# A change to a kernel

A Trainium2 kernel in Tile. Each change is traced through the code before it is run; then its result is given, and at the end why.

## The inputs

From the reference program:

~~~python
D_MODEL = 1024
BATCH = 1
SEQ = 512
DEPTH = 1
DEC_BATCH = 8
DEC_SEQ = 8
PAST_LEN = 4096
PAGE_SIZE = 128
N_META = 16
CHUNK = 64
CONV_W = 4
RMS_EPS = 1e-6
GDN_HEADS = 4
GDN_DK = 128
GDN_DV = 128
GDN_WIDTH = GDN_HEADS * GDN_DV
GDN_CONV_DIM = GDN_HEADS * (2 * GDN_DK + GDN_DV)
MLSTM_HEADS = 4
MLSTM_DK = 128
MLSTM_DV = 128
MLSTM_WIDTH = MLSTM_HEADS * MLSTM_DV
MLSTM_CONV_DIM = 2 * MLSTM_HEADS * MLSTM_DK
IN_SPLITS = (GDN_HEADS * GDN_DK, GDN_HEADS * GDN_DK, GDN_HEADS * GDN_DV, GDN_HEADS, GDN_HEADS, GDN_HEADS * GDN_DV,
             MLSTM_HEADS * MLSTM_DK, MLSTM_HEADS * MLSTM_DK, MLSTM_HEADS * MLSTM_DV, MLSTM_HEADS, MLSTM_HEADS, MLSTM_HEADS * MLSTM_DV,
             D_MODEL, D_MODEL)
N_IN = 2 * (GDN_HEADS * (2 * GDN_DK + 2 * GDN_DV + 2)) + 2 * D_MODEL
PEER_HEADS = 8
N_KEYS = 128
N_EXPERTS = N_KEYS * N_KEYS
PEER_TOPK = 16
PEER_DQ = 256
KEY_HALF = PEER_DQ // 2
PEER_BLOCK = 128
kernel_name = 'hybrid_gdn_mlstm_peer_step'
~~~

The reference program's inputs, by name, type and shape:

~~~text
x_prompt: float32 [1, 512, 1024]
x_sample: float32 [8, 8, 1024]
state_gdn_S: float32 [1, 8, 4, 128, 128]
state_gdn_conv: float32 [1, 8, 3, 1536]
state_mlstm_C: float32 [1, 8, 4, 128, 128]
state_mlstm_n: float32 [1, 8, 4, 128]
state_mlstm_m: float32 [1, 8, 4]
state_mlstm_conv: float32 [1, 8, 3, 1024]
meta_tokens: float32 [16, 1024]
norm_mix: float32 [1, 1024]
w_in: float32 [1, 1024, 6160]
conv_gdn: float32 [1, 4, 1536]
gdn_a_log: float32 [1, 4]
gdn_dt_bias: float32 [1, 4]
gdn_out_norm: float32 [1, 128]
conv_mlstm: float32 [1, 4, 1024]
mlstm_i_bias: float32 [1, 4]
mlstm_f_bias: float32 [1, 4]
mlstm_out_norm: float32 [1, 4, 128]
w_branch: float32 [1, 1024, 1024]
w_out: float32 [1, 1024, 1024]
norm_ffn: float32 [1, 1024]
peer_w_query: float32 [1, 1024, 2048]
peer_sub_keys: float32 [1, 8, 2, 128, 128]
peer_u: float32 [1, 16384, 1024]
peer_v: float32 [1, 16384, 1024]
norm_final: float32 [1024]
~~~

## The kernel

This version passes the check below. Parts that the changes do not touch are left out, as marked.

~~~python
from collections import deque
from contextlib import ExitStack
import numpy as np
import concourse.bass as bass
import concourse.tile as tile
from concourse import mybir
F32 = mybir.dt.float32
F32R = mybir.dt.float32r
BF = mybir.dt.bfloat16
F16 = mybir.dt.float16
I32 = mybir.dt.int32
U32 = mybir.dt.uint32
# ... lines 13 to 18 left out
P = 128
D = 1024
KC = D // P
NMETA = 16
LP = 528
NB, LS = 8, 8
T = LP + NB * LS
HT = T // 2
H = 4
DK = 128
BLK = [(0, 16), (16, 128), (144, 128), (272, 128), (400, 128), (528, 64)]
NBL = len(BLK)
EPS = 1e-6
NEG = -1e30
SC = DK ** -0.5
EXT = 3 + LP + NB * (LS + 3)
NT = T - NMETA
PH = 8
NK = 128
TOPK = 16
SEG = [(256, NT - 256), (0, 256)]
NX = 64
XG = P // NX
XK = PH * TOPK // XG
NROW = 2 * (PH * TOPK + XK)
# ... lines 44 to 50 stand in the diff
NCAND = 8 * TOPK + 8
JG = 8
WB = 4
KEEP = 16
OLD = 11
GL = 16
NP = NK // 2
HALF, SCAT = 4.17, 0.9
WL, MUL = 1.14, 0.95
GU, GV = 1.2, 1.22
GQ0, GQ1, GQ2, GTAIL = 1.35, 2.3, 1.8, 10
def consts():
    s = np.arange(P)[:, None]
    c = np.arange(P)[None, :]
    f = {}
    f["ident"] = np.eye(P)
    f["ones"] = np.ones((P, P))
    f["iota"] = np.broadcast_to(np.arange(P)[None, :], (P, P))
    f["maskp"] = np.where(s <= c, 0.0, NEG)
    smp = (s // LS == c // LS) & (s <= c)
# ... lines 71 to 73 left out
    f["blks"] = ((s // LS == c // LS) & (s < 64) & (c < 64)) * 1.0
# ... lines 75 to 84 left out
    for k, v in f.items():
        cols[k] = (o, v.shape[1])
        o += v.shape[1]
# ... lines 88 to 105 left out
class Net:
    def __init__(self, tc, I, O, dbg=None):
        self.tc, self.nc, self.I, self.O, self.dbg = tc, tc.nc, I, O, dbg or {}
        self.Sg = self.Cm = None
    def pool(self, name, bufs=1, **kw):
        return self.tc.tile_pool(name=name, bufs=bufs, **kw)
    def split(self, hi, lo, src, eng=None):
        self.last_hi = self.nc.scalar.activation(hi, src, AF.Copy)
        self.last_lo = (eng or self.nc.vector).tensor_sub(lo, src, hi.bitcast(F32))
    def mm3(self, out, wh, wl, xh, xl, start, stop):
        mm = self.nc.tensor.matmul
        mm(out, wh, xh, start=start, stop=False)
        mm(out, wh, xl, start=False, stop=False)
        self.last_mm = mm(out, wl, xh, start=False, stop=stop)
    def weights(self, src, n=KC, lo=None, pool=None):
        nc = self.nc
        raw = self.wraw.tile([P, n, P], F32, name="wr", tag="wr")
        self.last_raw = nc.sync.dma_start(raw, src)
# ... lines 124 to 127 left out
    def rsqrt(self, v, work, tags=("rsq", "rst"), behind=None, **kw):
        nc = self.nc
        r = work.tile(list(v.shape), F32, name="rsq", tag=tags[0], **kw)
        t = work.tile(list(v.shape), F32, name="rst", tag=tags[1], **kw)
        root = nc.scalar.activation(r, v, AF.Sqrt)
        if behind is not None:
            self.after(root, behind)
# ... lines 135 to 137 left out
        nc.vector.tensor_scalar(t, t, -0.5, 1.5, op0=ALU.mult, op1=ALU.add)
        nc.vector.tensor_mul(v, r, t)
    def rms_row(self, src, n, ps, pss, work):
        nc = self.nc
        row = ps.tile([1, 512], F32, name="rmsrow", tag="rmsbc")
        for k in range(KC):
            self.rms_add(row[:, :n], src[k], k, work)
        col = pss.tile([P, 8], F32, name="rmscol", tag="rmscol")
        t = ps.tile([P, 512], F32, name="rmsbc", tag="rmsbc")
        return self.rms_end(row[:, :n], n, col, t, work)
    def rms_add(self, row, src, k, work, bufs=2):
        nc = self.nc
        if k == 0:
            self.sqs = q = work.tile(list(src.shape), F32, name="rmssum", tag="rmssum", bufs=1)
        else:
            q = work.tile(list(src.shape), F32, name="rmssq", tag="rmssq", bufs=bufs)
        nc.scalar.activation(q, src, AF.Square)
# ... lines 155 to 157 left out
        if k >= n:
            self.last_mm = nc.tensor.matmul(row, self.c("ones")[:, :1], q if k > n else self.sqs, start=k == n, stop=k == KC - 1)
    def rms_end(self, row, n, col, t, work):
# ... lines 161 to 163 left out
        rw = work.tile([1, n], F32, name="rmsrw", tag="rmsrw")
# ... lines 165 to 169 left out
        return self.rms_cols(col, t, [min(P, n - b * P) for b in range(nb)], work)
    def rms_cols(self, col, t, ws, work):
        nc = self.nc
        nb = len(ws)
        r = work.tile([P, nb], F32, name="rmsr")
        nf = sum(w == P for w in ws)
        if nf < nb:
            nc.vector.memset(r, 1.0)
            w = ws[nf]
            nc.vector.tensor_scalar(r[:w, nf:], col[:w, nf:], 1.0 / D, EPS, op0=ALU.mult, op1=ALU.add)
        nc.vector.tensor_scalar(r[:, :nf], col[:, :nf], 1.0 / D, EPS, op0=ALU.mult, op1=ALU.add)
        self.rsqrt(r, work)
        for b, w in enumerate(ws):
            nc.tensor.matmul(t[:, b * P:b * P + w], r[:w, b:b + 1].to_broadcast([w, P]), self.c("ident")[:w, :w],
# ... lines 184 to 191 left out
    def build(self):
        tc, nc, I, O = self.tc, self.nc, self.I, self.O
        self.right = ExitStack()
        with self.pool("const") as cp, self.pool("wraw", 3) as self.wraw, self.pool("whl", 2) as self.whl, \
# ... lines 196 to 200 left out
            self.yd = self.dp.tile([P, KC, ND], F32, name="yd")
            with self.pool("const1") as c1, self.pool("xn") as self.xp:
                self.cst = c1.tile([P, CST.shape[1] - C0], F32, name="cst")
                self.lvl = c1.tile([P, LVL.shape[1]], U8, name="lvl")
                self.par = c1.tile([P, NPAR - PAR0], F32, name="par")
                self.mixers()
            with self.pool("y") as yp:
                self.xt = [yp.tile([P, D], F32, name=f"xt{x}") for x in range(2)]
                self.yt = [yp.tile([P, D], F32, name=f"yt{x}") for x in range(2)]
                self.gi = [yp.tile([P, 3, n], I32, name=f"gi{x}") for x, n in enumerate((PH * TOPK, XK))]
                self.ga = [yp.tile([P, n], F32, name=f"ga{x}") for x, n in enumerate((PH * TOPK, XK))]
                with self.pool("x2") as xp:
                    self.x2h = [xp.tile([P, NT], F32R, name=f"x2h{k}") for k in range(KC)]
                    self.x2l = [xp.tile([P, NT], F32R, name=f"x2l{k}") for k in range(KC)]
                    self.merge()
                    self.scored()
                    self.first = len(nc.cur_bb.bb.instructions)
                    self.hidden()
                self.experts()
                self.right.close()
                self.in_order(self.first)
    def in_order(self, first):
        last = {}
        for i in self.nc.cur_bb.bb.instructions[first:]:
# ... lines 225 to 232 left out
    def first_chunks(self):
        nc, I = self.nc, self.I
# ... lines 235 to 237 left out
        with self.pool("nin", 1) as wp, self.pool("ninw", 3) as w2:
            one = wp.tile([P, 1], F32, name="one")
            nc.vector.memset(one, 1.0)
            nc.scalar.activation(one, one, AF.Copy)
# ... lines 242 to 246 left out
            for k in range(KC):
                g = self.p("norm_mix")[:, k:k + 1]
                nc.scalar.activation(self.xnh[k], x[k], AF.Copy, scale=g)
                nc.vector.scalar_tensor_tensor(self.xnl[k], x[k], g, self.xnh[k].bitcast(F32), op0=ALU.mult, op1=ALU.subtract)
# ... lines 251 to 263 left out
            nc.vector.tensor_scalar(v, v, 1.0 / D, EPS, op0=ALU.mult, op1=ALU.add)
            self.rsqrt(v, wp)
            for b0 in range(0, nb, 4):
                t = self.pmx.tile([P, 512], F32, name="rmsbc", tag="mx")
                m = min(512, T - b0 * P)
                for o in range(0, m, P):
                    n = min(P, m - o)
                    b = b0 + o // P
                    nc.tensor.matmul(t[:, o:o + n], v[:n, b:b + 1].to_broadcast([n, P]), self.c("ident")[:n, :n], start=True, stop=True)
                nc.scalar.activation(self.rb[:, b0 * P:b0 * P + m], t[:, :m], AF.Copy)
        return acc
    def masks(self):
        w = LVL.shape[1] // 4
        for j in range(4):
            t = self.wk.tile([P, T], F32, name="och", tag="och", bufs=3)
            self.nc.sync.dma_start(t[:, :w], self.I["lvl"][:, j * w:(j + 1) * w])
            self.nc.gpsimd.tensor_copy(self.lvl[:, j * w:(j + 1) * w], t[:, :w])
    def in_chunk(self, i, w=None, o=0):
# ... lines 282 to 284 left out
        for k in range(KC):
            for j in range(2):
                sl = slice(o + j * n, o + (j + 1) * n)
                self.mm3(ps[j][:, :n], wh[:, k, :], wl[:, k, :], self.xnh[k][:, sl], self.xnl[k][:, sl], k == 0, k == KC - 1)
        return ps
    def conv_chunk(self, i, g, h, sq=None, ps=None):
        nc = self.nc
        ps = ps or self.in_chunk(i)
        ext = self.wk.tile([P, EXT], F32, name="ext", tag="ext", bufs=2)
# ... lines 294 to 305 left out
        ct = self.wk.tile([P, EXT], F32, name="cvt", tag="cvt", bufs=2)
# ... lines 307 to 315 left out
        if sq is not None:
            s = self.wk.tile([P, T], F32, name="sqc", tag="cvt", bufs=2)
            nc.scalar.activation(s, out, AF.Square)
            for j in range(2):
                sl = slice(j * HT, (j + 1) * HT)
# ... lines 321 to 324 left out
    def load(self, g, bi, name, bufs=2):
        s0, n = BLK[bi]
# ... lines 327 to 329 left out
    def scalars(self):
# ... lines 331 to 338 left out
        for j in range(2):
            sl = slice(j * HT, (j + 1) * HT)
# ... lines 341 to 345 left out
        for bi, (s0, n) in enumerate(BLK):
            nc.tensor.transpose(pst[:n, bi, :], row[:, s0:s0 + n], self.c("ident")[:16, :16])
        sc = cp.tile([P, NBL, 16], F32, name="sc")
# ... lines 349 to 374 left out
        sp = t("sp", 8)
        nc.vector.scalar_tensor_tensor(sp, q, 2.0, tt, op0=ALU.mult, op1=ALU.add)
# ... lines 377 to 410 left out
        for dst, src in ((lf, gl[:, :, 4:8]), (li, logi)):
# ... lines 412 to 429 left out
        for bi, (s0, n) in enumerate(BLK):
# ... lines 431 to 434 left out
        for lo, hi, sel in ((0, 1, "selm"), (1, 5, "selp"), (5, 6, "sels")):
# ... lines 436 to 485 left out
    def bc(self, rows, r, bi, name):
        s0, n = BLK[bi]
# ... lines 488 to 495 left out
    def ck(self, name, shape, bufs=2, dt=F32):
        if name in ("kbg", "ofin", "on", "osq", "Z", "dl"):
            bufs = 1
        return self.ckp.tile(shape, dt, name=name, tag=name, bufs=bufs)
# ... lines 500 to 509 left out
    def finish(self, on, bi, gate, out):
        s0, n = BLK[bi]
# ... lines 512 to 518 left out
    def gdn_block(self, bi):
        nc = self.nc
        mm = nc.tensor.matmul
        s0, n = BLK[bi]
        sl = slice(0, n)
        samp = bi == NBL - 1
        first = bi == 0
        k4, v4 = self.load(1, bi, "k4"), self.load(2, bi, "v4")
        if not first:
            q4, gate = self.load(0, bi, "q4"), self.load(6, bi, "gate", 1)
# ... lines 529 to 562 left out
            py = self.pmx.tile([P, H, P], F32, name="py", tag="mx")
# ... lines 564 to 613 left out
        else:
            S = self.Sg
            for h in range(H):
                mm(pu[:n, h, :], Y[:n, h, :n], vb[:n, h, :], start=True, stop=first)
                if not first:
                    mm(pu[:n, h, :], wT[:, h, :n], S[:, h, :], start=False, stop=True)
            nc.vector.tensor_copy(dl[:n], pu[:n])
            for h in range(H if not first else 0):
                mm(po[:n, h, :], qd[:, h, :n], S[:, h, :], start=True, stop=False)
                mm(po[:n, h, :], at[:n, h, :n], dl[:n, h, :], start=False, stop=True)
            pS = self.pmx.tile([P, H, P], F32, name="pS", tag="mx")
            for h in range(H):
                mm(pS[:, h, :], ke[:n, h, :], dl[:n, h, :], start=True, stop=True)
            Sn = self.Sg = self.ck("S", [P, H, P])
            if first:
                nc.vector.tensor_copy(Sn, pS)
            else:
                nc.vector.tensor_tensor(Sn, S, self.colb(self.eGe[:, bi, :], P), op=ALU.mult)
                nc.vector.tensor_tensor(Sn, Sn, pS, op=ALU.add)
            if bi == NBL - 2:
                nc.sync.dma_start(self.O["p_S"], Sn)
            if first:
# ... lines 636 to 639 left out
        nc.vector.tensor_reduce(ss[:n], sq[:n], axis=AX.X, op=ALU.add)
        nc.vector.tensor_scalar(ss[:n], ss[:n], 1.0 / DK, EPS, op0=ALU.mult, op1=ALU.add)
        self.rsqrt(ss[:n], self.ckp)
        on = self.ck("on", [P, H, P])
        nc.vector.tensor_tensor(on[:n], po[:n], self.colb(ss, n), op=ALU.mult)
        self.finish(on, bi, gate, self.spo[0])
    def masked(self, x, tag):
        t = self.ck(tag, [P, NB, 64])
        self.nc.gpsimd.tensor_tensor(t, x[:, None, :].to_broadcast([P, NB, 64]),
                                     self.c("bmask").rearrange("p (b c) -> p b c", b=NB), op=ALU.mult)
        return t
    def samp_state(self, S, k, v, ge, out, w=P):
        nc = self.nc
        vm = self.ck("vm", [64, NB, P + 1], bufs=1)
        nc.vector.tensor_tensor(vm[:, :, :w], v[:, None, :].to_broadcast([64, NB, w]),
                                self.c("ind64x8")[:64, :, None].to_broadcast([64, NB, w]), op=ALU.mult)
        nc.vector.tensor_tensor(S, S, ge[:, :, None].to_broadcast([P, NB, w]), op=ALU.mult)
        g = 512 // w
        for b in range(0, NB, g):
# ... lines 659 to 662 left out
            nc.vector.tensor_tensor(S[:, b:b + g_, :], S[:, b:b + g_, :], pv, op=ALU.add)
        nc.sync.dma_start(out, S)
    def ml_block(self, bi):
        nc = self.nc
        mm = nc.tensor.matmul
        s0, n = BLK[bi]
        sl = slice(0, n)
        samp = bi == NBL - 1
        first = bi == 0
        k4, v4 = self.load(4, bi, "k4"), self.load(5, bi, "v4")
        W = P + 1
        if not first:
            q4, gate = self.load(3, bi, "q4"), self.load(7, bi, "gate", 1)
# ... lines 676 to 678 left out
            for h in range(H):
                mm(pk[:n, h, :n], k4[:, h, sl], q4[:, h, sl], start=True, stop=True)
            at = self.ck("at", [P, H, P])
            nc.vector.scalar_tensor_tensor(at[:n, :, :n], pk[:n, :, :n], SC, d[:n, :, :n], op0=ALU.mult, op1=ALU.mult)
        pt = self.tok(k4, sl, n)
        kw = self.ck("ke", [P, H, P])
        nc.vector.tensor_tensor(kw[:n], pt[:n], self.colb(self.wk_[:, bi, :], n), op=ALU.mult)
        pt = self.tok(v4, sl, n)
        va = self.ck("vb", [P, H, W])
        nc.gpsimd.memset(va[:, :, P:], 1.0)
        nc.scalar.activation(va[:n, :, :P], pt[:n], AF.Copy)
        if not first:
            qs = self.bc(self.rowd, 12, bi, "kb")
            nc.vector.tensor_tensor(qs[:, :, :n], q4[:, :, sl], qs[:, :, :n], op=ALU.mult)
            pn = [self.pmx.tile([P, 2, W], F32, name=f"pn{j}", tag="mx") for j in range(2)]
        if samp:
            for h in range(H):
                C = self.ck("Ss", [P, NB, W], bufs=2)
# ... lines 697 to 699 left out
                for b in range(NB):
                    mm(o, qm[:, b, :], C[:, b, :], start=b == 0, stop=False)
                mm(o, at[:n, h, :n], va[:n, h, :], start=False, stop=True)
                self.samp_state(C, kw[:n, h, :], va[:n, h, :], self.sdec[:, h, :], self.O["s_C"][h], w=W)
        else:
            C = self.Cm
            for h in range(H if not first else 0):
                o = pn[h // 2][:n, h % 2, :]
                mm(o, qs[:, h, :n], C[:, h, :], start=True, stop=False)
                mm(o, at[:n, h, :n], va[:n, h, :], start=False, stop=True)
            Cn = self.Cm = self.ck("S", [P, H, W])
            if not first:
                nc.vector.tensor_tensor(Cn, C, self.colb(self.dec[:, bi, :], P, W), op=ALU.mult)
            for j in range(2):
                pC = self.pmx.tile([P, 2, W], F32, name="pC", tag="mx")
                for h in (2 * j, 2 * j + 1):
                    mm(pC[:, h % 2, :], kw[:n, h, :], va[:n, h, :], start=True, stop=True)
                cj = Cn[:, 2 * j:2 * j + 2, :]
                if first:
                    nc.vector.tensor_copy(cj, pC)
                else:
                    nc.vector.tensor_tensor(cj, cj, pC, op=ALU.add)
            if bi == NBL - 2:
                nc.sync.dma_start(self.O["p_C"], Cn)
            if first:
# ... lines 725 to 733 left out
        nc.vector.tensor_reduce(ss[:n], sq[:n], axis=AX.X, op=ALU.add)
        nc.vector.tensor_mul(ss[:n], ss[:n], rd[:n])
        nc.vector.tensor_mul(ss[:n], ss[:n], rd[:n])
        nc.vector.tensor_scalar(ss[:n], ss[:n], 1.0 / DK, EPS, op0=ALU.mult, op1=ALU.add)
        self.rsqrt(ss[:n], self.ckp)
        nc.vector.tensor_mul(ss[:n], ss[:n], rd[:n])
        on = self.ck("on", [P, H, P])
        for j in range(2):
            nc.vector.tensor_tensor(on[:n, 2 * j:2 * j + 2, :], pn[j][:n, :, :P],
                                    ss[:n, 2 * j:2 * j + 2, None].to_broadcast([n, 2, P]), op=ALU.mult)
        self.finish(on, bi, gate, self.spo[1])
    def gate_chunk(self, i, g, h, func=None, gain=None):
# ... lines 746 to 749 left out
        out = self.wk.tile([P, T], F32, name="och", tag="och", bufs=3)[:, :2 * n]
        for j in range(2):
            sl = slice(j * n, (j + 1) * n)
            nc.vector.tensor_mul(out[:, sl], ps[j][:, :n], self.rb[:, o + j * n:o + (j + 1) * n])
# ... lines 754 to 758 left out
    def mixers(self):
        tc, nc, I, O = self.tc, self.nc, self.I, self.O
        with self.pool("col") as self.colp, self.pool("wk") as self.wk, \
                self.pool("pacc", 4, space=PSUM) as self.pacc, self.pool("pmx", 4, space=PSUM) as self.pmx, ExitStack() as ck:
            acc = self.first_chunks()
            self.ckp = ck.enter_context(self.pool("ck"))
# ... lines 765 to 774 left out
            rows = self.colp.tile([2 * H, T], F32, name="l2rows", tag="rows", bufs=2)
            nc.sync.dma_start(rows, self.l2d)
            self.rsqrt(rows, self.wk, ("cvt", "cvt"), bufs=2)
            nc.vector.tensor_scalar(rows[:H], rows[:H], SC, None, op0=ALU.mult)
            self.l2n = self.dp.tile([2 * H, T], F32, name="l2n")
            nc.sync.dma_start(self.l2n, rows)
# ... lines 781 to 798 left out
    def branches(self):
        nc = self.nc
        op = self.right.enter_context(self.pool("oT", side="right"))
        self.o = oh, ol = [], []
        for c in range(KC):
            t = op.tile([P, NT], F32, name="oraw", tag="ld", bufs=3)
            nc.sync.dma_start(t, self.spo[c // H][:, c % H, NMETA:])
            oh.append(op.tile([P, NT], F32R, name=f"oh{c}"))
            ol.append(op.tile([P, NT], F32R, name=f"ol{c}"))
            self.split(oh[c], ol[c], t)
    def merge(self):
        tc, nc, I = self.tc, self.nc, self.I
        oh, ol = self.o
        with self.pool("mg") as mp, self.pool("mw", 2) as wp, \
                self.pool("mps", 4, space=PSUM) as ps, self.pool("mps2", 1, space=PSUM) as ps2, self.pool("mps3", 1, space=PSUM) as ps3:
            mh = [mp.tile([P, NT], F32R, name=f"mh{c}") for c in range(KC)]
            ml = [mp.tile([P, NT], F32R, name=f"ml{c}") for c in range(KC)]
            for d in range(KC):
                wh, wl = self.weights(I["w_br"][d])
                sg = []
                for g in range(2):
                    t = wp.tile([P, NT], F32, name=f"sg{g}", tag=f"sg{g}")
                    nc.sync.dma_start(t, self.spl[8 + 2 * g + d // H][:, d % H, NMETA:])
                    sg.append(t)
                for o, w in SEG:
                    pa = [ps.tile([P, 512], F32, name="pbr", tag="ps") for _ in range(2)]
# ... lines 825 to 833 left out
            self.right.close()
            yp = self.right.enter_context(self.pool("yacc", side="right"))
            self.y = [yp.tile([P, NT], F32, name=f"y{k}") for k in range(KC)]
            for o, w in SEG:
                for e in range(KC):
                    x = wp.tile([P, NT], F32, name="xr", tag="ld")
# ... lines 840 to 844 left out
                    nc.vector.tensor_tensor(self.y[e][:, o:o + w], x[:, :w], po[:, :w], op=ALU.add)
                self.norm(o, w, "norm_ffn", self.ffn_sink(o, w, ps3, wp), ps2, ps2, wp)
            for k in range(KC):
                nc.sync.dma_start(self.yd[:, k, :], self.y[k][:, :ND])
            self.right.close()
# ... lines 850 to 856 left out
    def ffn_sink(self, o, w, ps, wp):
        nc = self.nc
        hold = {}
        if o + w == NT:
            nc.gpsimd.memset(self.yt[1], 0.0)
        def sink(k, t):
            self.split(self.x2h[k][:, o:o + w], self.x2l[k][:, o:o + w], t)
            if o + w == NT:
                for x, (dst, v, a) in enumerate(((self.xt, t, w - NG), (self.yt, self.y[k], ND))):
                    if k % 2 == 0:
                        hold[x] = ps.tile([P, 2, 2, P], F32, name=f"xtp{x}", tag=f"xtp{x}")
                    m = P if x == 0 else NX
                    nc.tensor.transpose(hold[x][:, 0, k % 2, :], v[:, a + NX:], self.c("ident"))
                    u = v[:, a:a + NX]
                    if x == 0:
                        u = wp.tile([P, P], F32, name="xnr", tag="xnr")
                        nc.scalar.activation(u.rearrange("p (a b) -> p a b", b=NX), v[:, None, a:a + NX].to_broadcast([P, XG, NX]), AF.Copy)
                    nc.tensor.transpose(hold[x][:m, 1, k % 2, :], u, self.c("ident"))
                    if k % 2:
                        for z, n in enumerate((P, m)):
                            nc.scalar.activation(dst[z][:n, (k - 1) * P:(k + 1) * P], hold[x][:n, z].rearrange("p a b -> p (a b)"), AF.Copy)
# ... lines 878 to 884 stand in the diff
            v.max_index(si[:n, 0:8], sv[:n, 0:8], src)
        for t, (src, sv, si) in zip(ts, rows):
            v.match_replace(t[:n], sv[:n, 0:8], src, NEG)
        for t, (src, sv, si) in zip(ts, rows):
            v.max(sv[:n, 8:16], t[:n])
        for t, (src, sv, si) in zip(ts, rows):
            v.max_index(si[:n, 8:16], sv[:n, 8:16], t[:n])
# ... lines 892 to 898 stand in the diff
        rp = self.rp = self.tmp.enter_context(self.pool("rt", 1))
        self.iob = rp.tile([P, NK], F16, name="iob")
        nc.vector.tensor_copy(self.iob, self.c("iota"))
        self.idb = rp.tile([P, P], BF, name="idb")
        nc.vector.tensor_copy(self.idb, self.c("ident"))
        self.io16 = rp.tile([P, TOPK, TOPK], BF, name="io16")
        nc.vector.tensor_copy(self.io16, self.c("iota")[:, :TOPK, None].to_broadcast([P, TOPK, TOPK]))
        self.sv = rp.tile([P, nblk, PH, 2, TOPK], F32, name="sv")
        self.si = rp.tile([P, nblk, PH, 2, TOPK], U32, name="si")
# ... lines 908 to 937 stand in the diff
                if o == 0:
                    for s in range(3):
                        self.fetch(s)
                        self.hi(s)
# ... lines 942 to 967 stand in the diff
        a, r, t = small("ra"), small("rb"), small("rt")
        nc.vector.tensor_copy(a[:n], au[:n])
        nc.vector.tensor_copy(r[:n], bu[:n])
# ... lines 971 to 1010 stand in the diff
        nc, ps = self.nc, self.ps
        t0, n = self.blks[b]
        i, j, g = self.sel[b]
        pg = ps.tile([P, 4, P], F32, name="ptg", tag="ps")
        pt = [pg[:, x].bitcast(BF) for x in (1, 2)]
        for p, v in zip(pt, (i, j)):
            nc.tensor.transpose(p[:, :n], v[:n], self.idb[:n, :n])
        pg = pg[:, 0]
        nc.tensor.transpose(pg[:, :n], g[:n], self.c("ident")[:n, :n])
        self.sel[b] = (*pt, pg)
    def taken(self, b):
# ... lines 1022 to 1028 stand in the diff
        gs = self.wp.tile([P, P], F32, name="gs", tag="gs")
        nc.vector.tensor_scalar(gs[:, :n], g[:, :n], GSC, None, op0=ALU.mult)
        nc.vector.tensor_copy(self.ijg[:, 2, sl], gs[:, :n])
        nc.vector.tensor_sub(self.glo[:, sl], gs[:, :n], self.ijg[:, 2, sl])
        self.spread(t0 // TG)
        yield 1.3
    def spread(self, q):
        if q in self.rep:
            return
        r = self.rep[q] = self.wp.tile([P, 3, TG, 8], F16, name="rep8", tag="rep8")
        self.nc.scalar.activation(r, self.ijg[:, :, q * TG:(q + 1) * TG, None].to_broadcast([P, 3, TG, 8]), AF.Copy)
    def onehots(self, q, last):
        nc = self.nc
        N8, E8 = NK // 8, 8
        if not last:
            self.spread(q + 1)
        r = self.rep[q]
        io = self.iob.rearrange("p (n e) -> p n e", e=E8)[:, None].to_broadcast([P, TG, N8, E8])
        oh = [self.wp.tile([P, TG, N8, E8], F16, name=f"oh{x}", tag=f"oh{x}") for x in range(4)]
        def rb(x):
            return r[:, x, :, None, :].to_broadcast([P, TG, N8, E8])
        nc.vector.tensor_tensor(oh[1], io, rb(1), op=ALU.is_equal)
        yield 0.61
        nc.vector.tensor_tensor(oh[0], io, rb(0), op=ALU.is_equal)
        yield 0.61
# ... lines 1054 to 1056 left out
        yield 0.65
    def scaled(self, q, oh):
        for t in range(TG):
            c = q * TG + t
            self.nc.scalar.activation(oh[3][:, t], oh[1][:, t], AF.Copy, scale=self.glo[:, c:c + 1])
    def scatter(self, q, oh):
        nc = self.nc
        self.credit += SCAT
        if q % 2 == 0:
            self.st = self.wp.tile([P, NK, TB], F32, name="wst", tag="wst")
        st = self.st
        pws = []
        for t4 in range(TG // 4):
            pw = self.ps.tile([P, 4, NK], F32, name="pw", tag="ps")
            for u in range(4):
                t = t4 * 4 + u
                for x in range(2):
                    nc.tensor.matmul(pw[:, u, :], oh[0][:, t], oh[2 + x][:, t], start=x == 0, stop=x == 1)
            pws.append(pw)
        self.later(1, self.stored, q, st, pws)
    def stored(self, q, st, pws):
        nc = self.nc
        for t4, pw in enumerate(pws):
            o = q % 2 * TG + t4 * 4
            nc.scalar.activation(st[:, :, o:o + 4], pw.rearrange("p t j -> p j t"), AF.Copy, scale=1.0 / GSC)
        if q % 2:
            nc.sync.dma_start(self.wd[q // 2], st)
    def route(self):
# ... lines 1085 to 1107 stand in the diff
                    yield from self.onehots(q, q == q1 - 1)
                    hot = self.half
        b = hots()
        for x in selects():
            yield x
            while (y := next(b)) > 0:
                yield y
        yield from b
    def gather_begin(self):
        nc = self.nc
# ... lines 1118 to 1123 stand in the diff
            kind, k, r = "u", 0, s
        elif s < 2 * len(runs) * GL - GL:
            k, r = divmod((s - GL) // 2, GL)
            kind, k = ("v", k) if s % 2 else ("u", k + 1)
        else:
            kind, k, r = "v", len(runs) - 1, s % GL
        z, k = runs[k]
        c = k * GL + r
        t = self.gp.tile([P, D], F32, name="gr", tag="gr")
        x = 0 if kind == "u" else 1
        src = self.I["v"].rearrange("j i k d -> (j i) (k d)") if x else self.I["ur"]
        nc.gpsimd.indirect_dma_start(out=t, out_offset=None, in_=src,
                                     in_offset=bass.IndirectOffsetOnAxis(ap=self.gi[z][:, x, c:c + 1], axis=0))
        self.rows.append((t, kind, z, k, r, c))
    def gather(self):
        nc = self.nc
        t, kind, z, k, r, c = self.rows.popleft()
        self.gdone += 1
        sl = slice(k * GL, (k + 1) * GL)
        gi, ga, xt, yt = self.gi[z], self.ga[z], self.xt[z], self.yt[z]
        if kind == "u":
            nc.vector.scalar_tensor_tensor(t, t, 1.0, xt, op0=ALU.mult, op1=ALU.mult, accum_out=ga[:, c:c + 1])
            if r == GL - 1:
                nc.scalar.activation(ga[:, sl], ga[:, sl], AF.Gelu)
            self.gather_begin()
            return GU
        if r == 0:
            nc.vector.tensor_mul(ga[:, sl], ga[:, sl], gi[:, 2, sl].bitcast(F32))
        nc.vector.scalar_tensor_tensor(yt, t, ga[:, c:c + 1], yt, op0=ALU.mult, op1=ALU.add)
        self.gather_begin()
        return GV
    def gather_out(self):
# ... lines 1156 to 1158 left out
        for x in range(1, XG):
            t = self.gp.tile([P, D], F32, name="gr", tag="gr")
            nc.sync.dma_start(t[:NX], y1[x * NX:(x + 1) * NX])
            part.append(t)
        for z, (y, n, o) in enumerate(((y0, P, NX), (y1[:NX], NX, 0))):
            for t in part if z else ():
                nc.vector.tensor_add(y, y, t[:NX])
                yield 1.25
            t = self.gp.tile([P, D], F32, name="gr", tag="gr")[:n]
            v = self.gp.tile([P, 1], F32, name="gv", tag="gv", bufs=1)[:n]
            nc.vector.scalar_tensor_tensor(t, y, 1.0, y, op0=ALU.mult, op1=ALU.mult, accum_out=v)
            nc.vector.tensor_scalar(v, v, 1.0 / D, EPS, op0=ALU.mult, op1=ALU.add)
            yield 1.6
            self.rsqrt(v, self.gp, bufs=1)
            nc.vector.scalar_tensor_tensor(t, y, v, self.gf[:n], op0=ALU.mult, op1=ALU.mult)
            nc.sync.dma_start(self.O["yg"][o:o + n], t)
            yield 2.5
    def after(self, ins, anchor):
        self.tc.add_manual_dep(ins.ins, anchor.ins.name,
                               mybir.DependencyInfo(mybir.DependencyClass.NoSync, mybir.DependencyReason.DATA), reason="order")
    def later(self, halves, f, *a):
        self.due.append((self.half + halves, f, a))
    def run_due(self):
        now = [x for x in self.due if x[0] <= self.half]
        self.due = [x for x in self.due if x[0] > self.half]
        for _, f, a in sorted(now, key=lambda x: (x[1] == self.scatter) - (x[1] == self.scaled)):
            f(*a)
    def fill(self, us):
        self.credit += us
        while self.credit > 0:
            if self.gcred >= 1 and self.rows:
                self.gcred -= 1
                self.credit -= self.gather()
                continue
            c = next(self.routing, None) if self.routing else None
            if c is None:
                self.routing = None
                self.credit = min(self.credit, 0.0)
                return
            if c < 0:
                self.credit = min(self.credit, 1.0)
                return
            self.credit -= c
    def fetch(self, s):
        if s < 2 * NK:
            raw = self.raws[s] = (self.wraw if s % 7 < 3 else self.whl).tile([P, KC, P], F32, name="wr", tag=("wr", "wr", "wr", "wh", "wh", "wl", "wl")[s % 7])
            self.nc.sync.dma_start(raw, self.I["u"][s] if s < NK else self.I["v"][(s - NK - KEEP) % NK])
    def fetchz(self, k):
        if NP + KEEP // 2 <= k < 2 * NP:
            z = self.zs[k] = self.zp.tile([P, 2, ND], F32, name="gz", tag="gz")
            self.nc.sync.dma_start(z, self.gz[k - NP - KEEP // 2])
    def hi(self, s):
        if s < 2 * NK:
            w = self.up.tile([P, KC, P], F32R, name="uh", tag="uh")
            self.nc.scalar.activation(w, self.raws[s], AF.Copy)
            self.ws[s] = [w, None]
    def lo(self, s):
        if s < 2 * NK:
            w = self.ws[s][1] = self.up.tile([P, KC, P], F32R, name="ul", tag="ul", bufs=3)
            self.nc.vector.tensor_sub(w, self.raws.pop(s), self.ws[s][0].bitcast(F32))
    def hidden(self):
# ... lines 1220 to 1228 stand in the diff
            self.fetch(s)
        todo = None
        for k in range(NP):
            if k == NP - KEEP // 2:
                assert self.routing is None and not self.due
                self.tmp.close()
                self.kp, self.wjp, self.ap = (self.right.enter_context(self.pool(n, b, side="right"))
                                              for n, b in (("keep", 1), ("wj", 2), ("ah", 2)))
            kept = k >= NP - KEEP // 2
            z = self.kp.tile([P, 2, ND], F32, name=f"gk{k}") if k >= NP - KEEP // 2 + 3 else self.zp.tile([P, 2, ND], F32, name="gz", tag="gz")
            if kept:
                self.zs[k + KEEP // 2] = z
            for h in range(2):
                self.half = 2 * k + h
                p = self.pz.tile([P, 512], F32, name="pz", tag="acc")
                wh, wl = self.ws.pop(self.half)
                for c in range(KC):
                    self.mm3(p[:, :ND], wh[:, c, :], wl[:, c, :], self.x2h[c][:, :ND], self.x2l[c][:, :ND], c == 0, c == KC - 1)
                if todo:
                    nc.scalar.activation(*todo, AF.Gelu)
                    if h == 0 and not last_kept:
                        nc.sync.dma_start(self.gz[k - 1], last_z)
                todo = (z[:, h], p[:, :ND])
                self.gcred += (GQ1 if kept else GQ0) if self.gready else 0
                self.fetch(self.half + 7)
                self.hi(self.half + 3)
# ... lines 1255 to 1259 left out
                self.lo(self.half + 2)
                if h == 0:
                    self.fetchz(k + 3)
                self.gates(self.half - NK + JG + 3)
# ... lines 1264 to 1266 left out
    def gates(self, s):
        if not 0 <= s < NK:
            return
        g, p = divmod(s, JG)
        if p == 0:
            self.wj.append(self.wjp.tile([P, ND // TB, JG, TB], F32, name="wj", tag="wj")) if g else None
            if g == 0:
                self.wj = [self.wjp.tile([P, ND // TB, JG, TB], F32, name="wj", tag="wj")]
        b, j = p * WB, (g * JG - KEEP) % NK
        m = min(WB, ND // TB - b)
# ... lines 1277 to 1279 left out
    def prepare(self, k):
# ... lines 1281 to 1288 left out
        ah = self.ap.tile([P, 2, ND], F32R, name="ah", tag="ah")
        nc.scalar.activation(ah, z, AF.Copy)
        self.fill(HALF - WL - MUL)
        def rest():
            al = self.ap.tile([P, 2, ND], F32R, name="al", tag="al")
# ... lines 1294 to 1296 left out
    def experts(self):
        tc, nc, I = self.tc, self.nc, self.I
        self.half += 1
        self.run_due()
        with self.pool("ew", 1) as wp, self.pool("ey", 1, space=PSUM) as yps:
# ... lines 1302 to 1304 left out
            self.y = [wp.tile([P, ND], F32, name=f"yr{k}") for k in range(KC)]
            rate = (NROW - self.gdone - KEEP * GQ2) / (2 * (NP - GTAIL) - KEEP)
            for k in range(NP, 2 * NP):
                ah, al = self.as_.pop(k)
                for h in range(2):
                    self.half = 2 * k + h
                    wh, wl = self.ws[self.half]
                    if k < 2 * NP - 1:
                        for d in range(KC):
                            self.mm3(py[d][:, :ND], wh[:, d, :], wl[:, d, :], ah[:, h], al[:, h], self.half == NK, False)
                    self.gcred += GQ2 if k < NP + KEEP // 2 else rate
                    self.fetch(self.half + 7)
                    self.hi(self.half + 3)
# ... lines 1318 to 1323 left out
                    if self.gready and self.gdone == NROW:
                        self.gready, self.routing = False, self.gather_out()
                    self.lo(self.half + 2)
                    self.gates(self.half - NK + JG + 3)
                if k == NP + 4:
                    nc.sync.dma_start(self.gf, I["gain"].to_broadcast([P, D]))
                    for d in range(KC):
                        nc.sync.dma_start(self.y[d], self.yd[:, d, :])
            for _ in self.routing or ():
                pass
            nb = (ND + P - 1) // P
            sq = [wp.tile([P, ND], F32, name="rmssum" if d == 0 else "rmssq", tag="rmssum" if d == 0 else "rmssq", bufs=1 if d == 0 else 3)
                  for d in range(KC)]
            for d in range(KC):
                for h in range(2):
                    w = self.ws[2 * NK - 2 + h]
                    self.mm3(py[d][:, :ND], w[0][:, d, :], w[1][:, d, :], ah[:, h], al[:, h], False, h == 1)
                nc.vector.tensor_add(self.y[d], self.y[d], py[d][:, :ND])
# ... lines 1342 to 1344 left out
            col, t = py[0][:, :nb], py[1][:, :ND]
            w = [min(P, ND - b * P) for b in range(nb)]
# ... lines 1347 to 1350 left out
            rb = wp.tile([P, ND], F32, name="rb")
            nc.scalar.activation(rb, rs, AF.Copy)
            for k in range(KC):
                g = self.p("norm_final")[:, k:k + 1]
                o = wp.tile([P, ND], F32, name="yo", bufs=KC)
                if k in (2, 6):
                    nc.scalar.activation(o, self.y[k], AF.Copy, scale=g)
# ... lines 1358 to 1361 left out
def layouts(x):
# ... lines 1363 to 1367 left out
    def chunks(w):
        return w.reshape(KC, P, w.shape[1] // P, P).transpose(2, 1, 0, 3)
# ... lines 1370 to 1377 left out
    A["keys"] = f("peer_sub_keys")[0].transpose(3, 0, 1, 2).reshape(P, 2 * PH, NK)
    A["ur"] = f("peer_u")[0]
    A["u"] = f("peer_u")[0].reshape(NK, NK, KC, P).transpose(1, 3, 2, 0)
    A["v"] = f("peer_v")[0].reshape(NK, NK, KC, P).transpose(1, 0, 2, 3)
    par = np.zeros((P, NPAR), np.float32)
    def put(n, v):
        o, wd = PAR[n]
        par[:v.shape[0], o:o + wd] = v
# ... lines 1386 to 1409 left out
OUTS = {"p_m": (H, 1), "s_m": (H, NB), "p_S": (P, H, P), "s_S": (H, P, NB, P), "p_C": (P, H, P + 1),
        "s_C": (H, P, NB, P + 1), "conv": (P, 20, 27), "y": (P, KC, ND), "yg": (NG, D)}
def results(r):
    y = np.concatenate([r["y"].transpose(2, 1, 0).reshape(ND, D), r["yg"]])
# ... lines 1414 to 1423 left out
def kernel(**inputs):
# ... lines 1425 to 1428 left out
    I = {k: nc.dram_tensor("in_" + k, v.shape, mybir.dt.from_np(v.dtype), kind="ExternalInput").ap() for k, v in arrays.items()}
# ... lines 1430 to 1434 left out
~~~

## The check

Each version is built for the chip and then run in the instruction-level simulator with its race detector on. The run must end, and the outputs must be finite and agree with the reference within bounds. A version can fail by a data race, a semaphore race, a deadlock, NaN or inf, wrong values, a read of memory that it has not written, or a refusal by the build. The simulator fills memory that was never written with NaN and refuses most reads of bytes that still belong to an earlier tile. Tile gives a tile its slot at its first write; tiles of one tag take their slots in the order in which the code first writes them, while other ready work may be reordered; a deadlock over slots is found when the kernel is built. The race detector takes semaphore waits and drains, with what follows from them, as order. Queue order serves between TensorE's matmuls and transposes, except in the row-tile case below; on another engine it does not order a compute instruction's write after an earlier compute instruction's read, whatever the distance. It also counts as data races, when nothing orders them, two engines on one PSUM bank and 32-partition quadrant, reads included; two matmuls from different row tiles of one tiling mode into one bank and quadrant; and two Pool instructions in which different Q7 cores both read or both write the same 16 partitions, the cores being counted from each operand's start partition. A wait on an engine's compute instruction covers its earlier compute instructions. Most reads of SBUF or PSUM bytes last written under another tensor's name are refused, padding included.

## Change 1, to the kernel above

~~~diff
--- before.py
+++ after.py
@@ -44,7 +44,8 @@
 NG = P + NX
 ND = NT - NG
 SEGD = [(0, ND)]
-TBLK = [(NT - 2 * P, P), (0, P), (P, P), (2 * P, NT - 4 * P)]
+HB = PH // XG
+TBLK = [(ND - P, P), (0, P), (P, P)]
 GSC = 2.0 ** 15
 TB = 16
 TG = 8
@@ -878,7 +879,7 @@
         return sink
     def top16(self, n, work, *rows):
         v = self.nc.vector
-        ts = [work.tile([P, src.shape[-1]], F32, name="mr", tag=f"mr{src.shape[-1]}") for src, _, _ in rows]
+        ts = [work.tile([P, src.shape[-1]], F32, name="mr", tag=f"mr{src.shape[-1]}", bufs=2) for src, _, _ in rows]
         for src, sv, si in rows:
             v.max(sv[:n, 0:8], src)
         for src, sv, si in rows:
@@ -892,7 +893,7 @@
     def scored(self):
         tc, nc, I = self.tc, self.nc, self.I
         mm = nc.tensor.matmul
-        self.blks = [(NT - P, P)] + TBLK
+        self.blks = [(NT - P, P), (ND, NX)] + TBLK
         nblk = len(self.blks)
         self.tmp, self.psu = ExitStack(), ExitStack()
         self.pz, self.ps = (self.psu.enter_context(self.pool(n, b, space=PSUM)) for n, b in (("acc", 3), ("rps", 5)))
@@ -908,30 +909,49 @@
         self.ijg = rp.tile([P, 3, ND], F16, name="ijg")
         self.glo = rp.tile([P, ND], F32, name="glo")
         sv, si = self.sv, self.si
-        self.up = self.right.enter_context(self.pool("uw", 4, side="right"))
+        self.sp = self.tmp.enter_context(self.pool("sel", 1))
+        self.up, self.gp = (self.right.enter_context(self.pool(n, b, side="right")) for n, b in (("uw", 4), ("gat", 5)))
         self.raws, self.ws, self.zs, self.as_ = {}, {}, {}, {}
+        self.gstep, self.rows, self.sel, self.half, self.due = 0, deque(), {}, 0, []
         with self.pool("keys", 1) as kp, self.pool("qw", 2) as wp:
             keys = kp.tile([P, 2 * PH, NK], F32, name="keys")
             nc.sync.dma_start(keys, I["keys"])
             for o, w in SEG:
-                here = [(b, t0, n) for b, (t0, n) in enumerate(self.blks) if o <= t0 < o + w]
+                here = [b for b, (t0, n) in enumerate(self.blks) if o <= t0 < o + w and b != 1]
+                first = 2 * P if o + w == NT else w
                 def scores(c, q):
+                    h, x = divmod(c, 2)
                     pc = self.ps.tile([P, 3, NK], F32, name="psc", tag="ps")
-                    sc = wp.tile([P, 3, NK], F32, name="sc", tag="sc", bufs=12)
-                    for x, (b, t0, n) in enumerate(here):
-                        self.after(mm(pc[:n, x, :], q[:, t0 - o:t0 - o + n], keys[:, c, :], start=True, stop=True), self.last_mm)
-                    for x, (b, t0, n) in enumerate(here):
-                        nc.scalar.activation(sc[:n, x, :], pc[:n, x, :], AF.Copy)
-                        self.top16(n, wp, (sc[:n, x, :], sv[:, b, c // 2, c % 2, :], si[:, b, c // 2, c % 2, :]))
+                    sc = wp.tile([P, 2, NK], F32, name="sc", tag="sc", bufs=12)
+                    for y, b in enumerate(here):
+                        t = (self.blks[b][0] - o) if b else first
+                        self.after(mm(pc[:, y, :], q[:, t:t + P], keys[:, c, :], start=True, stop=True), self.last_mm)
+                    if o + w == NT:
+                        self.after(mm(pc[:, 2, :], q[:, P:2 * P], keys[:, c, :], start=True, stop=True), self.last_mm)
+                    nc.scalar.activation(sc, pc[:, :2], AF.Copy)
+                    for y, b in enumerate(here):
+                        self.top16(P, wp, (sc[:, y, :], sv[:, b, h, x, :], si[:, b, h, x, :]))
+                    if o + w == NT:
+                        g, k = divmod(h, HB)
+                        if g == 0:
+                            held[k, x] = wp.tile([P, NK], F32, name="sch", tag="sch", bufs=2 * HB)
+                        t, sl = held[k, x], slice(g * NX, (g + 1) * NX)
+                        nc.scalar.activation(t[sl], pc[sl, 2], AF.Copy)
+                        if g == XG - 1:
+                            self.top16(P, wp, (t, sv[:, 1, k, x, :], si[:, 1, k, x, :]))
+                held = {}
                 prev = None
                 for c in range(2 * PH):
                     wh, wl = self.weights(I["w_q"][c], lo=nc.gpsimd)
-                    q = wp.tile([P, 320], F32, name="qT", tag="qT")
+                    q = wp.tile([P, 3 * P], F32, name="qT", tag="qT")
                     pq = self.pz.tile([P, 512], F32, name="pq", tag="acc")
                     for k in range(KC):
                         self.mm3(pq[:, :w], wh[:, k, :], wl[:, k, :], self.x2h[k][:, o:o + w], self.x2l[k][:, o:o + w],
                                  k == 0, k == KC - 1)
-                    nc.scalar.activation(q[:, :w], pq[:, :w], AF.Copy)
+                    n = P + NX if o + w == NT else w
+                    nc.scalar.activation(q[:, :n], pq[:, :n], AF.Copy)
+                    if o + w == NT:
+                        nc.scalar.activation(q[:, n:], pq[:, P:w], AF.Copy)
                     if prev:
                         scores(*prev)
                     prev = (c, q)
@@ -942,26 +962,32 @@
                         if s < 2:
                             self.lo(s)
                 scores(*prev)
+                if o + w == NT:
+                    for _ in self.select(0):
+                        pass
+                    for _ in range(4):
+                        self.gather_begin()
     def select(self, b):
-        nc, wp, sv, si = self.nc, self.wp, self.sv, self.si
-        t0, n = self.blks[b]
-        s0, s1 = sv[:n, b, :, 0, :], sv[:n, b, :, 1, :]
-        cd = wp.tile([P, PH, NCAND], F32, name="cand", tag="cand", bufs=1)
+        nc, wp, sv, si = self.nc, self.sp, self.sv, self.si
+        n, H = P, HB if b == 1 else PH
+        f = H / PH
+        s0, s1 = sv[:n, b, :H, 0, :], sv[:n, b, :H, 1, :]
+        cd = wp.tile([P, H, NCAND], F32, name="cand", tag="cand")
         nc.vector.tensor_tensor(cd[:n, :, :P].rearrange("p h (a b) -> p h a b", a=8),
-                                s0[:, :, :8, None].to_broadcast([n, PH, 8, TOPK]),
-                                s1[:, :, None, :].to_broadcast([n, PH, 8, TOPK]), op=ALU.add)
-        nc.vector.tensor_tensor(cd[:n, :, P:], s0[:, :, 8:], s1[:, :, 0:1].to_broadcast([n, PH, 8]), op=ALU.add)
-        yield 1.35
-        tv = wp.tile([P, PH, TOPK], F32, name="tv", tag="tv", bufs=1)
-        ti = wp.tile([P, PH, TOPK], U32, name="ti", tag="ti", bufs=1)
-        for h in range(0, PH, 2):
+                                s0[:, :, :8, None].to_broadcast([n, H, 8, TOPK]),
+                                s1[:, :, None, :].to_broadcast([n, H, 8, TOPK]), op=ALU.add)
+        nc.vector.tensor_tensor(cd[:n, :, P:], s0[:, :, 8:], s1[:, :, 0:1].to_broadcast([n, H, 8]), op=ALU.add)
+        yield 0.2 + 1.15 * f
+        tv = wp.tile([P, H, TOPK], F32, name="tv", tag="tv")
+        ti = wp.tile([P, H, TOPK], U32, name="ti", tag="ti")
+        for h in range(0, H, 2):
             self.top16(n, wp, *((cd[:n, x, :], tv[:, x, :], ti[:, x, :]) for x in (h, h + 1)))
             yield 2.4
-        g = wp.tile([P, PH, TOPK], F32, name="gate", tag="gate")
-        nc.vector.tensor_tensor(g[:n], tv[:n], tv[:n, :, 0:1].to_broadcast([n, PH, TOPK]), op=ALU.subtract)
+        g = wp.tile([P, H, TOPK], F32, name="gate", tag="gate", bufs=2)
+        nc.vector.tensor_tensor(g[:n], tv[:n], tv[:n, :, 0:1].to_broadcast([n, H, TOPK]), op=ALU.subtract)
         nc.scalar.activation(g[:n], g[:n], AF.Exp)
         def small(name, dt=BF):
-            return wp.tile([P, PH, TOPK], dt, name=name, tag=name, bufs=1)
+            return wp.tile([P, H, TOPK], dt, name=name, tag=name)
         au, bu = small("au", U32), small("bu", U32)
         nc.vector.tensor_scalar(au[:n], ti[:n], 4, None, op0=ALU.logical_shift_right)
         nc.vector.tensor_scalar(bu[:n], ti[:n], 15, None, op0=ALU.bitwise_and)
@@ -971,40 +997,37 @@
         nc.vector.scalar_tensor_tensor(t[:n], a[:n], 8.0, r[:n], op0=ALU.is_ge, op1=ALU.mult)
         nc.vector.tensor_add(a[:n], a[:n], t[:n])
         nc.vector.tensor_sub(r[:n], r[:n], t[:n])
-        yield 1.9
+        yield 0.9 + f
         out = []
         for x, rank in enumerate((a, r)):
             sb = small(f"sb{x}")
-            nc.vector.tensor_copy(sb[:n], si[:n, b, :, x, :])
-            e = wp.tile([P, PH, TOPK, TOPK], BF, name="eq", tag="eq", bufs=1)
-            sx = wp.tile([P, PH, TOPK, TOPK], BF, name="sbx", tag="cand", bufs=1)
-            nc.scalar.activation(sx[:n], sb[:n, :, :, None].to_broadcast([n, PH, TOPK, TOPK]), AF.Copy)
-            nc.vector.tensor_tensor(e[:n], rank[:n, :, None, :].to_broadcast([n, PH, TOPK, TOPK]),
-                                    self.io16[:n, None].to_broadcast([n, PH, TOPK, TOPK]), op=ALU.is_equal)
-            yield 1.3
+            nc.vector.tensor_copy(sb[:n], si[:n, b, :H, x, :])
+            e = wp.tile([P, H, TOPK, TOPK], BF, name="eq", tag="eq")
+            sx = wp.tile([P, H, TOPK, TOPK], BF, name="sbx", tag="cand")
+            nc.scalar.activation(sx[:n], sb[:n, :, :, None].to_broadcast([n, H, TOPK, TOPK]), AF.Copy)
+            nc.vector.tensor_tensor(e[:n], rank[:n, :, None, :].to_broadcast([n, H, TOPK, TOPK]),
+                                    self.io16[:n, None].to_broadcast([n, H, TOPK, TOPK]), op=ALU.is_equal)
+            yield 0.2 + 1.1 * f
             nc.vector.tensor_tensor(e[:n], e[:n], sx[:n], op=ALU.mult)
-            yield 1.15
+            yield 0.1 + 1.05 * f
             w = TOPK
             while w > 1:
                 w //= 2
                 nc.vector.tensor_add(e[:n, :, :w, :], e[:n, :, :w, :], e[:n, :, w:2 * w, :])
-                yield (w * PH * TOPK) * 0.53e-3 + 0.1
+                yield (w * H * TOPK) * 0.53e-3 + 0.1
             v = small(f"ix{x}")
             nc.vector.tensor_copy(v[:n], e[:n, :, 0, :])
             out.append(v.rearrange("p h k -> p (h k)"))
-        sm = wp.tile([P, PH], F32, name="gsum", tag="gsum")
+        sm = wp.tile([P, H], F32, name="gsum", tag="gsum")
         nc.vector.tensor_reduce(sm[:n], g[:n], axis=AX.X, op=ALU.add)
         nc.vector.reciprocal(sm[:n], sm[:n])
-        nc.vector.tensor_tensor(g[:n], g[:n], sm[:n, :, None].to_broadcast([n, PH, TOPK]), op=ALU.mult)
+        nc.vector.tensor_tensor(g[:n], g[:n], sm[:n, :, None].to_broadcast([n, H, TOPK]), op=ALU.mult)
         g = g.rearrange("p h k -> p (h k)")
         if b < 2:
-            sl = slice(0 if b == 0 else P - NX, P)
-            gi = self.gi[0] if b == 0 else wp.tile([P, 3, PH * TOPK], I32, name="gis", tag="gis", bufs=1)
+            gi = self.gi[b]
             for x in range(2):
-                nc.vector.scalar_tensor_tensor(gi[sl, x, :], out[x][sl], float(NK), out[1 - x][sl], op0=ALU.mult, op1=ALU.add)
-            nc.vector.tensor_copy(gi[sl, 2, :].bitcast(F32), g[sl])
-            for x in range(XG if b else 0):
-                nc.sync.dma_start(self.gi[1][x * NX:(x + 1) * NX], gi[sl, :, x * XK:(x + 1) * XK])
+                nc.vector.scalar_tensor_tensor(gi[:, x, :], out[x], float(NK), out[1 - x], op0=ALU.mult, op1=ALU.add)
+            nc.vector.tensor_copy(gi[:, 2, :].bitcast(F32), g)
         self.sel[b] = (*out, g)
         yield 1.0
     def turned(self, b):
@@ -1022,7 +1045,6 @@
         nc = self.nc
         t0, n = self.blks[b]
         i, j, g = self.sel[b]
-        n = min(n, ND - t0)
         sl = slice(t0, t0 + n)
         for x, p in enumerate((i, j)):
             nc.vector.tensor_copy(self.ijg[:, x, sl], p[:, :n])
@@ -1085,23 +1107,19 @@
         nblk = len(self.blks)
         found = {}
         def selects():
-            for b in range(nblk):
+            for b in range(1, nblk):
                 yield from self.select(b)
-                if b:
+                if b > 1:
                     self.later(0, self.turned, b)
                 found[b] = self.half
-                if b == 0:
-                    for _ in range(4):
-                        self.gather_begin()
-                    self.gready = True
         def hots():
             hot = -1
-            for b in range(1, nblk):
+            for b in range(2, nblk):
                 while b not in found or self.half < found[b] + 2:
                     yield -1
                 yield from self.taken(b)
                 t0, n = self.blks[b]
-                q0, q1 = t0 // TG, min(t0 + n, ND) // TG
+                q0, q1 = t0 // TG, (t0 + n) // TG
                 for q in range(q0, q1):
                     while hot == self.half:
                         yield -1
@@ -1118,6 +1136,7 @@
         s = self.gstep
         if s == NROW:
             return
+        assert s < 4 * GL or 1 in self.sel
         self.gstep += 1
         runs = [(0, k) for k in range(4)] + [(1, k) for k in range(XK // GL)] + [(0, k) for k in range(4, PH * TOPK // GL)]
         if s < GL:
@@ -1220,9 +1239,9 @@
         tc, nc, I = self.tc, self.nc, self.I
         self.wd = self.dp.tile([ND // TB, P, NK, TB], F32, name="wd")
         self.gz = [self.dp.tile([P, 2, ND], F32, name=f"gz{j}") for j in range(NP - KEEP // 2)]
-        self.gstep, self.gdone, self.gcred, self.gready, self.rows = 0, 0, -2 * GQ0, False, deque()
-        self.half, self.credit, self.due, self.sel, self.rep = 0, 0.0, [], {}, {}
-        self.gp, self.zp = (self.right.enter_context(self.pool(n, b, side="right")) for n, b in (("gat", 5), ("gzp", 3)))
+        self.gdone, self.gcred, self.gready = 0, 0.0, True
+        self.half, self.credit, self.rep = 0, 0.0, {}
+        self.zp = self.right.enter_context(self.pool("gzp", 3, side="right"))
         self.wp = self.tmp.enter_context(self.pool("rw", 2))
         self.routing = self.route()
         for s in range(3, 7):
~~~

### Trace

1. The hunks in order.
 - Constants: `HB = 4`. TBLK goes to three full blocks, `[(256,128),(0,128),(128,128)]`, since ND = 576-192 = 384.
 - `top16`: the `mr` tag gets an explicit `bufs=2`.
 - `scored`, set-up: blks becomes [(448,128),(384,64),(256,128),(0,128),(128,128)]. Pool `sel` (1) is new, `gat` (5) opens earlier, and `sel`, `due`, `rows`, `gstep`, `half` are set here.
 - `scores`: the shapes of `q`, `sc` and `pc` use change, the `sch` tiles are new, and block 1 is packed by half the heads.
 - `select(0)` and four `gather_begin` calls move into `scored`.
 - `select`: H is 4 for b == 1, tiles come from `self.sp`, and `gi[1]` is written directly.
 - `taken`, `route`, `gather_begin`, `hidden`: the clip goes, block indices shift, an assert is added, counters change.

2. Segment 1 has o = 256, w = 320. `here` is [0, 2]: 448 and 256 lie in [256, 576), and b = 1 is excluded. Here `n = P + NX` = 192. `q[:, :192]` takes tokens 256..447, and `q[:, n:]`, 192 wide, takes `pq[:, 128:320]`, tokens 384..575. So q[0:128] is 256..383, q[128:256] is 384..447 twice, and q[256:384] is 448..575. Block 0 reads from `first` = 256, block 2 from 256-256 = 0, and the third matmul reads q[128:256]. All three match their blocks.

3. Segment 2 has o = 0, w = 256, so `here` is [3, 4] with t = 0 and 128. Only q[:, :256] is written. Are q[256:384] or pc[:, 2] read unwritten? The matmuls stop at column 256, and `nc.scalar.activation(sc, pc[:, :2], AF.Copy)` leaves out the third plane, so neither is touched.

4. PSUM: `pc` is 3*128*4 = 1536 bytes, one bank. Three `start=True` matmuls share it. The Trainium skill's page on PSUM says such a start clears the bits over the bank but not the data; each matmul is a complete group on its own columns, so nothing accumulates across them. The ACT reads are of the same tile, after the matmuls in code, and Tile serializes two engines on one bank of a tensor.

5. Packing. For c = 0, h = 0 and g, k = 0, 0: `held[0,0]` is made and partitions 0:64 are written from pc[0:64, 2]. For c = 7, h = 3 and the eighth `sch` tile is made; bufs is 8. For c = 8, h = 4 and g, k = 1, 0: partitions 64:128 of `held[0,0]` come from pc[64:128, 2], then `top16` fills sv[:, 1, 0, 0]. For c = 15, `held[3,1]` is completed. Both halves are written under that tile's name before the read. No ninth tile is requested, so the slots cannot block. `held` is bound before the first call to `scores`.

6. Does the layout agree with the gathers? Partitions 0..63 hold heads 0-3 of tokens 384..447 and 64..127 hold heads 4-7 of the same tokens. The removed DMAs put `gi[sl, :, x*XK:(x+1)*XK]` on partitions x*64 onward, which is the same arrangement. `xt[1]` repeats tokens from a = w - NG = 128, token 384, twice. HB*TOPK = 64 = XK, so `gi[1][:, x, :]` is filled completely, plane 2 too. sv[:, 1, 4:8] stays unwritten, but `select` reads only `:H`.

7. `select` in pool `sel`. Tag sizes come from H = 8 in `select(0)`; the H = 4 tiles are smaller and write everything they read: `cd` gets 128 + 8 columns, `e` and `sx` are full. `cand` serves `cd`, then `sx` twice, in code order, each after the last reader of the previous one. `gate` keeps two slots. `ix0` and `ix1` have one slot, and `turned(b)` must read them before the next `select` writes them; it is queued with `later(0, ...)`, and the next ix write comes several halves into the following `select`. Operands start at partition 0 throughout, and the int32 output of `scalar_tensor_tensor` is the form already used for `gi[0]`.

8. Space. Common: wraw 12288, whl 16384, y 19456, x2 36864, rt 15104, uw 28672, together 128768 bytes; with gat 20484 and sel about 14432 that is 163684. In `scored`, keys 8192 and qw add 3072+12288+1024+4096 = 20480, giving 192356. In `hidden`, gzp 9216 and rw about 34560 give 207460. The `const` pool adds to both, so `hidden` stays the larger of the two. It lost `gis` (1536 bytes) and a second `gsum` slot, and the other select tiles only changed pools, so its peak falls.

9. Pool order. Right side: uw, gat, gzp, then keep, wj, ah, the same order as before. Left: rt, sel, keys/qw (closed), rw, and `tmp` closes in reverse. No pool closes out of order.

10. Early gathers. `gather_begin` uses `gstep`, `rows`, `gi`, `gp`, all set in `scored` before the call. Four `gr` tiles of five are taken. `gi[0]` is complete, since its writes precede the four calls and Tile orders them by data. `hidden` no longer resets `rows`, `gstep`, `sel`, `due`, so the four rows and `sel[0]` survive.

11. Does `assert s < 4 * GL or 1 in self.sel` hold? Call s = 64 needs 60 gathers, at 1.35 per half about 44 halves. `select(1)` costs about 12.5, against about 1.4 of credit left per half after gathers: within the first ten halves. A z = 1 row is first fetched at s = 112 in any case.

12. Routing. `hots` runs b = 2, 3, 4: q 32..47, 0..15, 16..31, all 48 groups. The removed `min(n, ND - t0)` is not needed, as 256+128 = 384 = ND. Can `next(b)` run out inside the `selects` loop? It needs found[4], set only as `selects` ends, so it yields -1 until then. At k = 56 the code asserts `self.routing is None`: demand is about 77 for selects, 94 for `taken` and one-hots and 181 for gathers, against 112*(HALF - WL) = 339 plus 48*SCAT = 43. The exact `fill` calls are in left-out lines, but total demand falls: one `select` is gone and one halved, against some eight halves of earlier gathers.

13. Tail. By half 112 about 151 gathers are done, and `rate` is computed from `gdone`, near 1.8 per half, about 2.2 of credit. That reaches NROW before the end. `in_order` starts after `scored`; the moved instructions come earlier in code, so its edges do not pin them.

14. Weighing. No certain fault was found, nor one that depends on the schedule. The riskiest new access is the packed `sch` tile, read over 128 partitions after two half writes eight chunks apart; `bufs=2 * HB` and `if g == XG - 1` close it. What remains open is the credit timing in lines left out. The forecast is that this version passes.

Verdict before the run: it passes the check (chance of passing: 87 in 100).

### Result

The version passed the check.

## Why change 1 passed

A near version deadlocked:

~~~text
DeadlockException: Deadlock detected!
Tile gr_9167 (needed by I-9170, InstDMACopy from kernel.py::1154) is waiting for a slot of tag 'gr' (without tag= or offset=, a tile's tag is its name) of pool 'gat' (bufs=5); all of that tag's slots are held by gr_8130, gr_8134, gr_8138, gr_9062, gr_9116.
Tile mr_9072 (needed by I-9078, InstMatchReplace from kernel.py::888) is waiting for a slot of tag 'mr136' of pool 'sel' (bufs=1); all of that tag's slots are held by mr_9071.
[cut]
~~~

From that version to this one:

~~~diff
--- before.py
+++ after.py
@@ -880,5 +880,5 @@
     def top16(self, n, work, *rows):
         v = self.nc.vector
-        ts = [work.tile([P, src.shape[-1]], F32, name="mr", tag=f"mr{src.shape[-1]}") for src, _, _ in rows]
+        ts = [work.tile([P, src.shape[-1]], F32, name="mr", tag=f"mr{src.shape[-1]}", bufs=2) for src, _, _ in rows]
         for src, sv, si in rows:
             v.max(sv[:n, 0:8], src)
~~~

The easiest break is in `select`. It calls `top16` with two rows, `for x in (h, h + 1)`, on work pool `self.sp`, opened by `self.pool("sel", 1)`. Before the change those tiles came from `self.pool("rw", 2)`, which protected the same lines. Rule, from the code: `top16` writes both `mr` tiles by `match_replace` before the first is read by the later `v.max(sv[:n, 8:16], t[:n])` and `max_index`. In that order both tiles need slots at once, and `bufs=2` on the tile gives them.

The near version lacks only `bufs=2`. Its message says so: `mr_9072` waits for tag `mr136` of pool `sel` (bufs=1), held by `mr_9071`. The waiting I-9078 is an InstMatchReplace, and freeing `mr_9071` needs reads coded after it.

`select(0)` makes the same calls but precedes `self.first`. Likely its later reads could be scheduled first there, while `self.in_order(self.first)` pins order in `hidden`; that body is left out. The full `gr` tag is likely a consequence: its rows are released by Vector work behind the stuck instruction. The build stopped, so nothing reached a chip.

The trace in hindsight. The forecast was right, but no step tests what the near version broke. Step 1 lists `bufs=2`; step 8's 14432 bytes count two `mr136` slots; step 7 covers `cand`, `gate` and ix but not `mr136`, and step 14 names `sch` as riskiest.

False: step 11, "needs 60 gathers": four calls come first and each gather calls once, so s = 64 is the 61st gather's call, about 45 halves. Step 8, "gat 20484": unpadded, five `gr` plus `gv`, `rsq` and `rst` make 20492. Step 10, `gi` "set in `scored`": `build` makes those tiles, and `scored` only fills `gi[0]`.

Steps 12 and 13 rested on left-out `fill` calls and the `in_order` body. The pass settles the credit doubt of steps 12 and 14.

To carry over. When helper calls move to a pool with fewer slots, count for each tag how many tiles the helper writes before the first one's last read, above all where instruction order is pinned.
